# A change to a kernel

A Trainium2 kernel in raw Bass. Each change is traced through the code before it is run; then its result is given, and at the end why.

## The inputs

From the reference program:

~~~python
D_MODEL = 1024
BATCH = 1
SEQ = 128
DEPTH = 2
DEC_BATCH = 1
DEC_SEQ = 512
PAST_LEN = 128
GRID_W = 64
EPS = 1e-6
ROPE_BASE = 10000.0
Q_BLOCK = 128
N_BRANCH = 4
BRANCH_W = D_MODEL // 4
NA_HEADS = 4
NA_HEAD_DIM = 64
NA_KH = 8
NA_KW = 16
MLA_HEADS = 4
MLA_NOPE = 64
MLA_ROPE = 32
MLA_V = 64
MLA_Q_RANK = 384
MLA_KV_RANK = 256
DF_HEADS = 4
DF_HD = 32
DF_V = 64
SSM_HEADS = 4
SSM_P = 64
SSM_GROUPS = 2
SSM_N = 64
SSM_CONV = 3
SSM_CHUNK = 128
SSM_CONV_DIM = SSM_HEADS * SSM_P + 2 * SSM_GROUPS * SSM_N
N_EXPERTS = 16
EXPERT_FF = 1024
CAP_FACTOR = 2
IN_WIDTHS = (NA_HEADS * NA_HEAD_DIM, NA_HEADS * NA_HEAD_DIM, NA_HEADS * NA_HEAD_DIM,
             MLA_Q_RANK, MLA_KV_RANK, MLA_ROPE,
             DF_HEADS * 2 * DF_HD, DF_HEADS * 2 * DF_HD, DF_HEADS * DF_V,
             SSM_HEADS * SSM_P, SSM_HEADS * SSM_P, SSM_GROUPS * SSM_N, SSM_GROUPS * SSM_N, 2 * SSM_HEADS,
             N_BRANCH * D_MODEL)
IN_WIDTH = sum(IN_WIDTHS)
~~~

The reference program's inputs, by name, type and shape:

~~~text
x_prompt: float32 [1, 128, 1024]
x_sample: float32 [1, 512, 1024]
cache_na_k: float32 [1, 2, 128, 4, 64]
cache_na_v: float32 [1, 2, 128, 4, 64]
cache_mla_ckv: float32 [1, 2, 128, 256]
cache_mla_krope: float32 [1, 2, 128, 32]
cache_df_k: float32 [1, 2, 128, 4, 2, 32]
cache_df_v: float32 [1, 2, 128, 4, 64]
state_ssm: float32 [1, 2, 2, 4, 64, 64]
c: float32 [1, 1024]
c_ctx: float32 [1024]
mod_w: float32 [2, 1024, 6144]
mod_b: float32 [2, 6144]
norm1_g: float32 [2, 1024]
norm2_g: float32 [2, 1024]
w_in: float32 [2, 1024, 7080]
na_rel_bias: float32 [2, 4, 15, 31]
mla_q_norm_g: float32 [2, 384]
mla_kv_norm_g: float32 [2, 256]
mla_w_uq: float32 [2, 384, 384]
mla_w_ukv: float32 [2, 256, 512]
df_lambda: float32 [2, 4, 32]
df_subln_g: float32 [2, 64]
ssm_conv_w: float32 [2, 3, 512]
ssm_conv_b: float32 [2, 512]
ssm_dt_bias: float32 [2, 2, 4]
ssm_a_log: float32 [2, 2, 4]
ssm_d: float32 [2, 4]
ssm_norm_g: float32 [2, 256]
w_branch: float32 [2, 4, 256, 1024]
w_out: float32 [2, 1024, 1024]
router_w: float32 [2, 1024, 16]
exp_w_gate: float32 [2, 16, 1024, 1024]
exp_w_up: float32 [2, 16, 1024, 1024]
exp_w_down: float32 [2, 16, 1024, 1024]
final_norm_g: float32 [1024]
~~~

## The kernel

This version passes the check below. Parts that the changes do not touch are left out, as marked.

~~~python
import math
from contextlib import ExitStack, contextmanager
import numpy as np
import concourse.bass as bass
from concourse import mybir
F32 = mybir.dt.float32
F32R = mybir.dt.float32r
ALU = mybir.AluOpType
ACT = mybir.ActivationFunctionType
AXX = mybir.AxisListType.X
P = 128
D = 1024
KD = D // P
SAMPLE, PROMPT, CTX = 512, 128, 128
T = SAMPLE + PROMPT
NT = T // P
KEYS = SAMPLE + CTX + PROMPT
OWN_P = SAMPLE + CTX
DEPTH = 2
GRID_W = 64
ROWS = SAMPLE // GRID_W
EPS = 1e-6
HEADS = 4
# ... lines 24 to 26 left out
SLOTS = CAP_S + CAP_P
# ... lines 28 to 35 left out
class Count:
    def __init__(self, sem):
        self.sem, self.n = sem, 0
    def mark(self, ins):
        self.n += 1
        ins.then_inc(self.sem, 1)
        return self.n
    def link(self, eng, ins):
        self.mark(ins)
        eng.wait_ge(self.sem, self.n)
class Load:
    def __init__(self, sem):
        self.sem, self.n = sem, 0
# ... lines 49 to 58 left out
        def sem(name):
            s = own.enter_context(nc.semaphore(name + tag))
            sems.append(s.num)
            return s
# ... lines 63 to 75 left out
C_ID, C_LE, C_GE, C_ROT, C_BLK, C_ONE, C_SLOT, C_WIN = 0, 128, 256, 384, 512, 640, 768, 768 + SLOTS + 1
# ... lines 77 to 79 left out
V_MODB, V_N1, V_N2, V_QG, V_KVG, V_SUB, V_CW, V_CB, V_DTB, V_ALOG, V_SD, V_SG, V_LAM = (
# ... lines 81 to 97 left out
        g["ps"] = whole.enter_context(nc.psum_tensor("ps", [P, 8, 512], F32))
        g["cst"] = sb("cst", [P, C_END])
        g["x"] = sb("x", [P, KD, T])
        g["h"] = sb("h", [P, KD, T])
        g["vec"] = sb("vec", [P, V_END])
# ... lines 103 to 124 left out
                tensor(heads, "sz", [P, 2, T])
# ... lines 126 to 162 left out
IN_RAW, EXPERT_RAW = [P, 2, KD, 2 * P + 4], [P, 4, KD, 512]
# ... lines 164 to 178 left out
class Spread:
# ... lines 180 to 194 left out
        act.activation(self.tile[:, 0:1], self.g["cst"][:, C_ONE:C_ONE + 1], table)
# ... lines 196 to 198 left out
    def mean(self, v):
        v.wait_ge(self.sums_done, 1)
        v.tensor_scalar(self.tile[:], self.g["ps"][:, 6, 0:QW], 32.0 * 32.0 / D, 32.0 * 32.0 * EPS, ALU.mult, ALU.add).then_inc(self.ms_ready, 1)
    def reciprocal(self, v):
        v.wait_ge(self.root_ready, 1)
        v.reciprocal(self.tile[:], self.tile[:]).then_inc(self.rstd_ready, 1)
def spread_rows(pe, g, tile):
    for q in range(4):
        last = pe.matmul(spread_place(g)[:, q], g["cst"][32 * q:32 * q + 32, C_ONE:C_ONE + P], tile[32 * q:32 * q + 32], start=True, stop=True)
# ... lines 208 to 212 left out
def begin(nc, io, g):
    cond, silu, vec, x, h = g["cond"], g["silu"], g["vec"], g["x"], g["h"]
    with stage(nc, "") as (block, sem, sb):
        th = sb("cond_tanh", [P, KD, 2])
# ... lines 217 to 222 left out
        tanh_done, chain = sem("cond_tanh_done"), Count(sem("begin_vector_chain"))
        sq_ready, vsq_ready = sem("begin_sq_ready"), sem("begin_vector_sq_ready")
        @block.sync
        def _(sp):
# ... lines 227 to 231 left out
            sp.dma_start(vec[:], layer_row(io["vec"], 0)).then_inc(vec_loaded, 16)
# ... lines 233 to 237 left out
        def _(act):
            act.wait_ge(cond_loaded, 16)
            act.activation(th[:], cond[:], ACT.Tanh, scale=0.5).then_inc(tanh_done, 1)
            act.wait_ge(x_loaded, 16)
            for k in range(0, KD, 2):
                act.activation(h[:, k], x[:, k], ACT.Square).then_inc(sq_ready, 1)
            norm1.sqrt(act)
        @block.tensor
        def _(pe):
# ... lines 247 to 251 left out
            pe.wait_ge(chain.sem, 3)
# ... lines 253 to 272 left out
class Modulation:
    def __init__(self, io, g, layer, name, sem, sb, first, n, width, slots, bank, banks, held=0):
        self.io, self.g, self.layer, self.first, self.n, self.width = io, g, layer, first, n, width
        self.bank, self.banks, self.blocks = bank, banks, width // P
# ... lines 277 to 280 left out
        self.sums_done, self.rows_done, self.cols_done, self.added = (
            sem(name + "_mod_" + k) for k in ("sums_done", "rows_done", "cols_done", "added"))
# ... lines 283 to 320 left out
    def add_bias(self, v):
        a, z = self.first, self.first + self.blocks * self.n
        v.wait_ge(self.cols_done, self.n)
        v.tensor_tensor(self.g["mod"][:, a:z, :], self.columns_place().rearrange("p (a b) -> p a b", b=2),
                        self.g["vec"][:, V_MODB + a:V_MODB + z].unsqueeze(2).broadcast_to([P, z - a, 2]), ALU.add).then_inc(self.added, 1)
        v.wait_ge(self.added, 1)
    def gain(self, v, out, first, norm_gain):
        v.scalar_tensor_tensor(out=out, in0=self.g["mod"][:, first:first + KD, :], scalar=1.0,
                               in1=self.g["vec"][:, norm_gain:norm_gain + KD].unsqueeze(2).broadcast_to([P, KD, 2]),
                               op0=ALU.add, op1=ALU.mult).then_inc(self.added, 1)
MOD_AHEAD, MOD_CHUNKS = 16, 48
MOD_A = MOD_AHEAD // 4
PART_W, EVERY, FIRST = 512, 3, 5
QW = T // 4
def projections(nc, io, g, layer):
    ps, h, x, gain, shift = g["ps"], g["h"], g["x"], g["gs1"], g["mod"][:, 0:KD, :]
    kt, qt, v_sb, sx, sz = g["kt"], g["qt"], g["v"], g["sx"], g["sz"]
    cst = g["cst"]
    raw, raw_loaded = g["in_raw"], g["in_raw_loaded"]
    RAW, SPLIT, WV = 2, 2, IN_RAW[3]
    NU = FEATURE_UNITS + 2
    HALF = T // 2
# ... lines 343 to 356 left out
    with stage(nc, g["tag"]) as (block, sem, sb):
# ... lines 358 to 445 left out
        def _(v):
            def split_lo(i):
                v.wait_ge(w_hi_ready, i + 1)
                n = width(i)
                v.tensor_tensor(wlo[:, i % SPLIT, :, 0:n], raw[:, i % RAW, :, 0:n],
                                whi[:, i % SPLIT, :, 0:n].bitcast(F32), ALU.subtract).then_inc(w_lo_ready, 1)
            def normalise(k):
                v.tensor_tensor(quarters(h[:, k]), quarters(x[:, k]), spread_place(g), ALU.mult).then_inc(xn_ready, 1)
            def tokens_lo(k):
                v.wait_ge(h_hi_ready, k + 1)
                v.tensor_tensor(h_lo[:, k], h[:, k], h_hi[:, k].bitcast(F32), ALU.subtract).then_inc(h_lo_ready, 1)
            normalise(0)
            normalise(1)
            def first_lo(half, w_lo_done):
                v.wait_ge(first_hi_ready, half + 1)
                a = slice(half * (KD // 2), (half + 1) * (KD // 2))
                v.tensor_tensor(wlo[:, 0, a, 0:width(0)], raw[:, 0, a, 0:width(0)], whi[:, 0, a, 0:width(0)].bitcast(F32),
                                ALU.subtract).then_inc(w_lo_done, 1)
# ... lines 464 to 473 left out
        def _(act):
            def split_hi(i):
                act.wait_ge(raw_loaded[i % RAW], layer * (16 * NU // RAW) + 16 * (i // RAW + 1))
                if i >= SPLIT:
                    act.wait_ge(chunk_done, 2 * (i - SPLIT + 1))
                n = width(i)
                act.activation(whi[:, i % SPLIT, :, 0:n], raw[:, i % RAW, :, 0:n], ACT.Copy).then_inc(w_hi_ready, 1)
            def first_hi(half):
                act.wait_ge(raw_loaded[0], layer * (16 * NU // RAW) + 16)
                a = slice(half * (KD // 2), (half + 1) * (KD // 2))
                act.activation(whi[:, 0, a, 0:width(0)], raw[:, 0, a, 0:width(0)], ACT.Copy).then_inc(first_hi_ready, 1)
            first_hi(0)
            act.sem_inc(w_hi_ready, 1)
            for k in range(KD):
# ... lines 488 to 490 left out
                act.activation(h[:, k, 0:SAMPLE], h[:, k, 0:SAMPLE], ACT.Identity,
                               bias=shift[:, k, 0:1], scale=gain[:, k, 0:1]).then_inc(h_ready, 1)
                act.wait_ge(h_ready, k + 1)
                act.wait_ge(h_prompt_ready, k + 1)
                act.activation(h_hi[:, k], h[:, k], ACT.Copy).then_inc(h_hi_ready, 1)
# ... lines 496 to 506 left out
def latent_heads(nc, io, g, layer):
    ps, cst, vec, kt, qt, cq = g["ps"], g["cst"], g["vec"], g["kt"], g["qt"], g["cq"]
    qn, qr, kn, mv = g["qn"], g["qr"], g["kn"], g["mv"]
    SPLIT = ((0, SAMPLE, 0), (SAMPLE, T, OWN_P))
    def pair(b, n=T):
        return ps[:, b:b + 2].rearrange("p a b -> p (a b)")[:, 0:n]
    with stage(nc, g["tag"]) as (block, sem, sb):
# ... lines 514 to 547 left out
        def _(sp):
            up.start(sp, wuq[:], layer_row(io["w_uq"], layer).rearrange("(k p) n -> p k n", p=P))
            up.start(sp, wukv[:], layer_row(io["w_ukv"], layer).rearrange("(k p) n -> p k n", p=P))
            sp.dma_start(g["bias"][:], layer_row(io["bias"], layer)).then_inc(bias_loaded, 16)
# ... lines 552 to 556 left out
        def _(act):
# ... lines 558 to 564 left out
            for n in range(2):
                act.wait_ge(ms_ready, n + 1)
                act.activation(root[:, n], ms[:, n], ACT.Sqrt).then_inc(root_ready, 1)
            for i in range(NU):
                act.wait_ge(up_done, i + 1)
                for dst, a, z in units[i][0]:
                    act.activation(dst, pair(2 * ((i + 2) % 3), z), ACT.Copy).then_inc(up_copied, 1)
# ... lines 572 to 613 left out
        def _(v):
# ... lines 615 to 624 left out
            for n, width in ((0, QR), (1, KVR)):
                v.wait_ge(sums_done, n + 1)
                v.tensor_scalar(ms[:, n], ps[:, 4 + n, 0:QW], 32.0 * 32.0 / width, 32.0 * 32.0 * EPS, ALU.mult, ALU.add).then_inc(ms_ready, 1)
            for n in range(2):
                v.wait_ge(root_ready, n + 1)
                v.reciprocal(rstd[:, n], root[:, n]).then_inc(rstd_ready, 1)
# ... lines 631 to 644 left out
class Gates:
    KH = KD // 2
    HALF = T // 2
    def __init__(self, io, g, layer, name, sem, sb, first, bank, th):
        self.io, self.layer, self.first, self.th = io, layer, first, th
# ... lines 650 to 663 left out
    def store(self, sp, c):
        sp.wait_ge(self.tanh_done, 2 * c + 2)
        sp.dma_start(self.io["gate_rows"][self.first + c], self.th[:, c % 3]).then_inc(self.stored[c % 3], 16)
# ... lines 667 to 669 left out
    def split_hi(self, act, m):
        act.wait_ge(self.raw_loaded[m % 2], 16 * (m // 2 + 1))
        if m >= 3:
            c, kh = divmod(m - 3, 2)
            if kh == 0:
                act.wait_ge(self.first_used, c + 1)
            else:
                act.wait_ge(self.half_done, 2 * c + 2)
        act.activation(self.whi[:, m % 3], self.raw[:, m % 2], ACT.Copy).then_inc(self.w_hi_ready, 1)
    def split_lo(self, v, m):
        v.wait_ge(self.w_hi_ready, m + 1)
        v.tensor_tensor(self.wlo[:, m % 3], self.raw[:, m % 2], self.whi[:, m % 3].bitcast(F32), ALU.subtract).then_inc(self.w_lo_ready, 1)
    def half(self, pe, j):
# ... lines 683 to 698 left out
    def tanh(self, act, j):
# ... lines 700 to 703 left out
        act.activation(self.th[:, c % 3, o * self.HALF:(o + 1) * self.HALF], self.out, ACT.Tanh, scale=0.5).then_inc(self.tanh_done, 1)
ATTENTION_GATES = 20
def attention(nc, io, g, layer):
    ps, cst, vec, kt, qt, br = g["ps"], g["cst"], g["vec"], g["kt"], g["qt"], g["br"]
    qn, qr, kn, mv, vv, bias = g["qn"], g["qr"], g["kn"], g["mv"], g["v"], g["bias"]
# ... lines 709 to 722 left out
        units.append(dict(branch=branch, hd=hd, t=t, comp=comp, parts=parts, vals=vals, pair=pair,
                          scale=(64 ** -0.5, 96 ** -0.5, 32 ** -0.5)[branch],
                          biased=branch == NA and t < NT - 1,
                          last=branch != DF or comp == 1,
                          keys=(0, OWN_P) if t < NT - 1 else (OWN_P, KEYS)))
    for branch in (NA, MLA):
# ... lines 729 to 757 left out
    with stage(nc, g["tag"]) as (block, sem, sb):
# ... lines 759 to 777 left out
        chain = Count(sem("attention_vector_chain"))
# ... lines 779 to 841 left out
        def _(act):
# ... lines 843 to 856 left out
            def copy_turned(u):
# ... lines 858 to 862 left out
                act.activation(pt[:, o % 4, 0:n], ps[:, 4:6].rearrange("p a b -> p (a b)")[:, 0:n],
                               ACT.Copy).then_inc(turned_copied, 1)
# ... lines 865 to 878 left out
        def _(v):
# ... lines 880 to 925 left out
                v.tensor_copy(br[rows, x["branch"], x["hd"] // 2, x["t"] * P:(x["t"] + 1) * P],
                              ps[rows, out_bank, 0:P]).then_inc(pair_out_copied, 1)
            gates.split_lo(v, 0)
            gates.split_lo(v, 1)
            for i in range(NPAIR + 2):
# ... lines 931 to 940 left out
                if i + 2 < NG:
                    gates.split_lo(v, i + 2)
def ssm(nc, io, g, layer):
    ps, cst, vec, sx, sz, br = g["ps"], g["cst"], g["vec"], g["sx"], g["sz"], g["br"]
    CW = T + 2
    steps = [step for t in range(NT - 1) for step in ((0, t), (1, NT - 2 - t))] + [(0, NT - 1), (1, NT - 1)]
    NS = len(steps)
    with stage(nc, g["tag"]) as (block, sem, sb):
# ... lines 949 to 951 left out
        th = sb("conv_tanh", [P, 4, CW])
# ... lines 953 to 956 left out
        gm = sb("bc_masked", [P, NT, 2, 2, P])
        state = sb("state", [P, 2, 2, 2, 64])
        arep, seg, dec, mm = (sb(n, [P, 2, 4, P]) for n in ("a_rep", "seg", "dec", "mixing"))
        e0 = sb("exp_cum", [P, 3, 4, P])
# ... lines 961 to 974 stand in the diff
        df = br[:, 2]
        chain = Count(sem("ssm_vector_chain"))
        def last_col(dr):
            return P - 1 if dr == 0 else 0
# ... lines 979 to 995 left out
        def _(sp):
# ... lines 997 to 1005 left out
            sp.wait_ge(y_added, 2 * NS)
            sp.dma_start(layer_row(io["new_state"], layer), state[:, 1]).then_inc(state_out, 16)
            sp.wait_ge(state_out, 16)
        @block.scalar
        def _(act):
# ... lines 1011 to 1013 left out
            act.activation(thz, sz[:], ACT.Tanh, scale=0.5).then_inc(z_tanh, 1)
            gates.split_hi(act, 0)
            gates.split_hi(act, 1)
            act.activation(dsq, df, ACT.Square).then_inc(df_sq_ready, 1)
            act.wait_ge(df_ms_ready, 1)
            act.activation(drstd, drstd, ACT.Sqrt).then_inc(df_root_ready, 1)
            act.wait_ge(conv_ready, 1)
            act.activation(th[:], xc[:], ACT.Tanh, scale=0.5).then_inc(conv_tanh, 1)
# ... lines 1022 to 1027 left out
            for t in range(NT):
                act.wait_ge(tok_turned, t + 1)
                act.activation(xtok[:, t, :], ps[:, tok_bank(t), 0:384], ACT.Copy).then_inc(tok_copied, 1)
            def repeat(s):
# ... lines 1032 to 1034 left out
                act.activation(arep[:, s % 2], a8[:, t, 4 * dr:4 * dr + 4].unsqueeze(2).broadcast_to([P, 4, P]),
                               ACT.Copy).then_inc(rep_ready, 1)
            def gate_turn(js):
                for j in js:
                    gates.tanh(act, j)
                    if j + 2 < NG:
                        gates.split_hi(act, j + 2)
# ... lines 1042 to 1044 left out
            gates.split_hi(act, 4)
            for s in range(NS):
# ... lines 1047 to 1049 left out
                if s >= 3:
                    act.wait_ge(y_added, 2 * (s - 2))
# ... lines 1052 to 1054 left out
                if s >= 2:
                    act.wait_ge(mix_ready, s - 1)
                act.activation(we[:, s % 2], wd[:, s % 2], ACT.Exp).then_inc(w_ready, 1)
                act.wait_ge(seg_ready, s + 1)
                act.activation(dec[:, s % 2], seg[:, s % 2], ACT.Exp).then_inc(dec_ready, 1)
# ... lines 1060 to 1069 stand in the diff
                pool.wait_ge(dec_ready, 2 * s + 1)
                if s >= 2:
                    pool.wait_ge(y_done, s - 1)
                for gr in range(2):
                    lo = 64 * gr
# ... lines 1075 to 1078 left out
        def _(pe):
            gates.half(pe, 0)
# ... lines 1081 to 1085 left out
            gates.half(pe, 1)
# ... lines 1087 to 1093 left out
            gates.half(pe, 2)
# ... lines 1095 to 1117 left out
            def outputs(s):
# ... lines 1119 to 1121 left out
                if s >= 2:
                    pe.wait_ge(y_added, 2 * (s - 1))
# ... lines 1124 to 1130 left out
                pe.matmul(state_sums(s), xtok[:, t, 256:384], xw[:, s % 2].rearrange("p a b -> p (a b)"),
                          start=True, stop=True).then_inc(y_done, 1)
            for s in range(NS + 2):
                if s < NS:
                    decays(s)
                for j in gate_slots(s)[0:1]:
                    gates.half(pe, j)
                if s >= 2:
# ... lines 1139 to 1149 stand in the diff
            link(v.tensor_tensor(dtu[:], g["dtr"][:], vec[:, V_DTB:V_DTB + 8].unsqueeze(1).broadcast_to([P, NT, 8]), ALU.add))
            link(v.tensor_scalar(dtn[:], dtu[:], -1.0, None, ALU.mult))
            v.tensor_tensor(dtn[:], dtu[:], dtn[:], ALU.min).then_inc(dt_arg, 1)
            for c in range(4):
                if c in (1, 2):
                    gates.split_lo(v, c - 1)
                if c == 3:
                    v.wait_ge(df_sums_done, 1)
                    v.tensor_scalar(drstd[:, :, 0:SAMPLE], ps[:, 4:7:2, :], 1.0 / 64, EPS, ALU.mult, ALU.add)
                    v.tensor_scalar(drstd[:, :, SAMPLE:T], ps[:, 5, 0:2 * PROMPT].rearrange("p (a b) -> p a b", a=2), 1.0 / 64, EPS,
                                    ALU.mult, ALU.add).then_inc(df_ms_ready, 1)
                w = [vec[:, V_CW + 4 * tap + c:V_CW + 4 * tap + c + 1] for tap in range(3)]
                link(v.tensor_scalar(xc[:, c], sx[:, c, 0:CW], w[0], vec[:, V_CB + c:V_CB + c + 1], ALU.mult, ALU.add))
                link(v.scalar_tensor_tensor(out=xc[:, c], in0=sx[:, c, 1:1 + CW], scalar=w[1], in1=xc[:, c], op0=ALU.mult, op1=ALU.add))
                ins = v.scalar_tensor_tensor(out=xc[:, c], in0=sx[:, c, 2:2 + CW], scalar=w[2], in1=xc[:, c], op0=ALU.mult, op1=ALU.add)
                if c == 3:
                    ins.then_inc(conv_ready, 1)
                else:
                    chain.mark(ins)
            v.wait_ge(dt_exp, 1)
            v.tensor_scalar(dte[:], dte[:], 1.0, None, ALU.add).then_inc(dt_one, 1)
            def scale_df(c):
                link(v.reciprocal(drstd[:, c], drstd[:, c]))
                chain.mark(v.scalar_tensor_tensor(out=df[:, c], in0=df[:, c], scalar=sub[:, 0:1], in1=drstd[:, c],
                                                  op0=ALU.mult, op1=ALU.mult))
            v.wait_ge(df_root_ready, 1)
            link(v.tensor_scalar(sub[:], vec[:, V_SUB:V_SUB + 1], vec[:, V_LI + 1:V_LI + 2], None, ALU.mult))
# ... lines 1177 to 1179 left out
            v.tensor_tensor(xc[:], xc[:], th[:], ALU.mult).then_inc(conv_silu, 1)
# ... lines 1181 to 1230 left out
            def update(s):
                (dr, t), (banks, _) = steps[s], y_banks(s)
                lc = last_col(dr)
                v.wait_ge(y_done, s + 1)
                if s:
                    v.wait_ge(y_added, 2 * s)
                yt = y[:, :, t * P:(t + 1) * P]
                v.tensor_tensor(yt, yt, ps[:, banks[0]:banks[1] + 1, 0:P], ALU.add).then_inc(y_added, 1)
                for gr in range(2):
                    lo = 64 * gr
                    for m in range(2):
                        hd = 2 * gr + m
                        st = state[lo:lo + 64, t // 4, dr, m, :]
                        ins = v.scalar_tensor_tensor(out=st, in0=st, scalar=e0[lo:lo + 64, s % 3, hd, lc:lc + 1],
                                                     in1=state_sums(s)[lo:lo + 64, 64 * hd:64 * hd + 64], op0=ALU.mult, op1=ALU.add)
                        if hd == 3:
                            ins.then_inc(y_added, 1)
                        else:
                            chain.mark(ins)
            for s in range(NS + 2):
                if s < NS:
                    decays(s)
                for j in gate_slots(s)[0:1]:
                    if j + 2 < NG:
                        gates.split_lo(v, j + 2)
                if 1 <= s <= NS:
                    mixing(s - 1)
                for j in gate_slots(s)[1:2]:
                    if j + 2 < NG:
                        gates.split_lo(v, j + 2)
# ... lines 1261 to 1278 stand in the diff
    NU = (NC + KD) // PER
    HALF = T // 2
    HALVES = ((0, HALF, 0), (HALF, T, 1))
    PIECES = ((0, 0, HALF, 0), (0, HALF, SAMPLE, 1), (1, SAMPLE, T, 1))
    def pair(b):
        return ps[:, b:b + 2, 0:HALF]
    def halves(a):
        return a.rearrange("p (a b) -> p a b", a=2)
    with stage(nc, g["tag"]) as (block, sem, sb):
        raw = g["merge_raw"][:].rearrange("p a b c -> p (a b c)").rearrange("p (s k c) -> p s k c", s=RAW, k=KD)
# ... lines 1289 to 1295 stand in the diff
        wlo = sb("merge_w_lo", [P, SPLIT, KD, P], F32R)
        bm_hi = sb("branch_mix_hi", [P, KD + 2, T], F32R)
        bm_lo = sb("branch_mix_lo", [P, KD + 2, T], F32R)
        th = sb("gate_tanh_back", [P, THS, T])
        part_raw = g["mod_raw"]
# ... lines 1301 to 1303 left out
        after = {EVERY * i + FIRST: i for i in range(part.n)}
        assert EVERY * part.n + FIRST <= NC
        mix = h
        half_gate = sb("half_gate", [P, KD, 2])
        raw_loaded = [sem(f"merge_raw_loaded{i}") for i in range(RAW)]
        th_loaded = [sem(f"merge_gate_loaded{i}") for i in range(THS)]
        (x_loaded, br_hi_ready, br_lo_ready, w_hi_ready, w_lo_ready, added, mix_hi_ready, mix_lo_ready,
         proj_done, gated, out_done, x_added) = (
            sem("merge_" + n) for n in (
# ... lines 1313 to 1324 stand in the diff
                if i >= RAW:
                    sp.wait_ge(w_lo_ready, PER * (i - RAW + 1))
                W = PER * P
                if i * PER < NC:
                    n, c = divmod(i * W, D)
# ... lines 1330 to 1335 left out
            def load_gate(u):
                if THS <= u < THS + KD:
                    sp.wait_ge(gated, u - THS + 1)
                elif u >= THS + KD:
                    sp.wait_ge(added, u - THS - KD + 1)
                sp.dma_start(th[:, u % THS], io["gate_rows"][u]).then_inc(th_loaded[u % THS], 16)
# ... lines 1342 to 1345 left out
                load_gate(i)
            part.load(sp, 0)
            part.load(sp, 1)
            for u in range(THS, NC):
# ... lines 1350 to 1355 stand in the diff
                load_gate(u)
            for i in range(RAW + (NC - THS) // PER, NU):
                load_raw(i)
            sp.wait_ge(rw_init, 1)
# ... lines 1360 to 1366 left out
                    sp.wait_ge(w_lo_ready, NC + KD // 2 * (i + 1))
                    c = (2 + i) * PART_W
                    sp.dma_start(g["merge_raw"][:, i], src[:, :, c:c + PART_W]).then_inc(next_loaded, 16)
                sp.wait_ge(next_loaded, 64)
# ... lines 1371 to 1376 stand in the diff
                pe.matmul(dst, whi_, hi, start=first, stop=False)
                pe.matmul(dst, whi_, lo, start=False, stop=False)
                return pe.matmul(dst, wlo_, hi, start=False, stop=last)
            def square_sums(k):
                pe.wait_ge(sq_ready, k + 1)
                norm2.sums(pe, k, h[:, k])
            for u, (n, d) in enumerate(chunks):
                s = u % SPLIT
                pe.wait_ge(w_lo_ready, u + 1)
                if d == 0:
                    pe.wait_ge(br_lo_ready, 2 * n + 2)
                if u >= PAIRS:
                    pe.wait_ge(gated, u - PAIRS + 1)
                for k in range(2):
                    for a, z, o in HALVES:
# ... lines 1392 to 1397 stand in the diff
                    part.products(pe, after[u])
            part.columns(pe, part.n - 1)
            for d in range(KD):
                s = (NC + d) % SPLIT
# ... lines 1402 to 1404 left out
                else:
                    pe.wait_ge(gated, NC)
                for k in range(KD):
                    if d == 0:
                        pe.wait_ge(mix_lo_ready, k + 1)
                    for a, z, o in HALVES:
                        last = product(ps[:, 2 * (d % PAIRS) + o, 0:z - a], bm_hi[:, mix_slot(k), a:z], bm_lo[:, mix_slot(k), a:z],
                                       whi[:, s, k, :], wlo[:, s, k, :], k == 0, k == KD - 1)
                last.then_inc(out_done, 1)
                if d == BIAS_AT:
# ... lines 1415 to 1418 left out
                if d > BIAS_AT:
                    square_sums(d - BIAS_AT - 1)
            for k in range(KD - 1 - BIAS_AT, KD):
                square_sums(k)
            pe.wait_ge(bias_copied, 1)
            for q in range(4):
                last = pe.matmul(ps[32 * q:32 * q + 32, 4, 480:482], cst[0:32, C_ID:C_ID + 32], bias[0:32], start=True, stop=True)
# ... lines 1426 to 1437 left out
        def _(act):
            def split_hi(c):
                act.wait_ge(raw_loaded[c // PER % RAW], 16 * (c // PER // RAW + 1))
                last = c - SPLIT
                if last >= NC:
                    act.wait_ge(out_done, last - NC + 1)
                elif last >= 0:
                    act.wait_ge(proj_done, last + 1)
                hi, src = chunk_weights(whi, c)
                act.activation(hi, src, ACT.Copy).then_inc(w_hi_ready, 1)
            def mix_split_hi(d):
                act.wait_ge(added, 2 * KD + d + 1)
                if d == 0:
# ... lines 1451 to 1465 stand in the diff
            mix_split_hi(KD - 1)
            for c in range(NC + SPLIT, NC + KD):
                split_hi(c)
            norm2.load_table(act)
            for d in range(KD):
                act.wait_ge(x_added, d + 1)
                act.activation(h[:, d], x[:, d], ACT.Square).then_inc(sq_ready, 1)
            norm2.sqrt(act)
            act.wait_ge(norm2.rstd_ready, 1)
            act.activation(half_gate[:, 0, 0:1], cst[:, C_ONE:C_ONE + 1], ACT.Exp)
        @block.vector
        def _(v):
            def split_lo(c):
                v.wait_ge(w_hi_ready, c + 1)
                (lo, src), (hi, _) = chunk_weights(wlo, c), chunk_weights(whi, c)
                v.tensor_tensor(lo, src, hi.bitcast(F32), ALU.subtract).then_inc(w_lo_ready, 1)
            def mix_split_lo(d):
                v.wait_ge(mix_hi_ready, d + 1)
# ... lines 1484 to 1511 stand in the diff
            v.wait_ge(part.added, 2)
            v.wait_ge(rw_loaded, 16)
            for grp in range(2):
                v.scalar_tensor_tensor(out=rws[:, :, grp, :], in0=rw[:], scalar=32.0, in1=g["gs2"][:, :, grp:grp + 1].broadcast_to([P, KD, 32]),
                                       op0=ALU.mult, op1=ALU.mult).then_inc(rws_ready, 1)
            chain.link(v, v.tensor_scalar(half_gate[:], mod[:, 16:16 + KD, :], 0.5, None, ALU.mult))
            v.wait_ge(x_loaded, 16)
            for d in range(KD):
                v.wait_ge(out_done, d + 1)
                for grp, a, z, o in PIECES:
                    last = v.scalar_tensor_tensor(out=x[:, d, a:z], in0=ps[:, 2 * (d % PAIRS) + o, a - o * HALF:z - o * HALF],
                                                  scalar=half_gate[:, d, grp:grp + 1], in1=x[:, d, a:z], op0=ALU.mult, op1=ALU.add)
                last.then_inc(x_added, 1)
                if d + SPLIT < KD:
                    split_lo(NC + d + SPLIT)
                if d == BIAS_AT + 1:
                    v.wait_ge(bias_done, 1)
                    v.tensor_copy(bias[0:32], ps[0:32, 7, 480:482]).then_inc(bias_copied, 1)
            v.wait_ge(bias_done, 2)
            chain.link(v, v.tensor_copy(bias[:], ps[:, 4, 480:482]))
            v.tensor_tensor(bias[:, 1:2], bias[:, 1:2], bias[:, 0:1], ALU.subtract)
            norm2.mean(v)
            norm2.reciprocal(v)
def route(nc, io, g, layer):
    ps, cst, x, h, mod, pos, info, rms = (g[n] for n in ("ps", "cst", "x", "h", "mod", "pos", "tok_info", "rms2"))
    gain, shift, bias = g["gs2"], mod[:, 24:32, :], g["router_shift"]
# ... lines 1538 to 1544 left out
    with stage(nc, g["tag"]) as (block, sem, sb):
# ... lines 1546 to 1559 left out
        chain = Count(sem("route_vector_chain"))
# ... lines 1561 to 1565 left out
        def _(sp):
            for u in range(2):
                load_expert(sp, io, g, layer, 0, u // 2, u % 2, u)
            if more:
                sp.dma_start(g["vec"][:], layer_row(io["vec"], layer + 1)).then_inc(vec_loaded, 16)
            rows = io["tok_rows"].rearrange("(t p) d -> p t d", p=P)
            for half in range(2):
                sp.wait_ge(tok_copied, KD // 2 * (half + 1))
# ... lines 1574 to 1648 left out
        def _(act):
            act.wait_ge(spread_done, 1)
            act.activation(spread[:], spread_place(g), ACT.Copy).then_inc(spread_ready, 1)
            act.wait_ge(arg_ready, 1)
            act.activation(e[:], e[:], ACT.Exp).then_inc(exp_done, 1)
            def apply(k):
                act.wait_ge(xn_ready, k + 1)
                act.activation(h[:, k, 0:SAMPLE], h[:, k, 0:SAMPLE], ACT.Identity,
                               bias=shift[:, k, 0:1], scale=gain[:, k, 0:1]).then_inc(h_ready, 1)
                act.activation(h[:, k, SAMPLE:T], h[:, k, SAMPLE:T], ACT.Identity,
                               bias=shift[:, k, 1:2], scale=gain[:, k, 1:2]).then_inc(h_prompt_ready, 1)
            def copy_rows(i):
# ... lines 1661 to 1663 left out
                act.activation(part.rows[:, i % 2, :], part.sums(i), ACT.Copy).then_inc(part.rows_done, 1)
            apply(0)
            for k in range(KD):
# ... lines 1667 to 1670 left out
                act.activation(htok[:, :, k * P:(k + 1) * P],
                               ps[:, b:b + 2].rearrange("p a b -> p (a b)")[:, 0:T].rearrange("p (t d) -> p t d", t=NT),
                               ACT.Copy).then_inc(tok_copied, 1)
# ... lines 1674 to 1679 left out
        def _(v):
            link = lambda ins: chain.link(v, ins)
# ... lines 1682 to 1684 left out
            v.tensor_scalar(logit[HEAD:P, 32:QW], logit[HEAD:P, 32:QW], bias[HEAD:P, 1:2], None, ALU.add).then_inc(logit_ready, 1)
# ... lines 1686 to 1688 left out
            v.tensor_tensor(e[:], logits, mx[:].unsqueeze(2).broadcast_to([P, NT, NE]), ALU.subtract).then_inc(arg_ready, 1)
# ... lines 1690 to 1709 left out
def experts(nc, io, g, layer):
    ps, cst, rows, weight = (g[n] for n in ("ps", "cst", "rows", "weight"))
    RAW, SPLIT, KH = EXPERT_RAW[1], 4, KD // 2
# ... lines 1713 to 1725 left out
    with stage(nc, g["tag"]) as (block, sem, sb):
# ... lines 1727 to 1758 left out
        after = Spread(g, "exp", sem, behind[:, 0:QW])
# ... lines 1760 to 1808 left out
        def _(pool):
# ... lines 1810 to 1813 left out
            for e in range(2):
                pool.wait_ge(rows_ready, e + 1)
                gather(e)
                if e == 0:
                    pool.wait_ge(hi_ready, 1)
                    pool.tensor_tensor(wlo[:, 0], raw[:, 0, 0:KH], whi[:, 0].bitcast(F32), ALU.subtract).then_inc(first_lo_ready, 1)
# ... lines 1820 to 1832 left out
        def _(pe):
# ... lines 1834 to 1856 left out
            def expert(e, q, j, before_last, last_one):
# ... lines 1858 to 1861 left out
                else:
                    pe.wait_ge(xlo_ready, e + 2)
                    pe.wait_ge(gated, e + 1)
# ... lines 1865 to 1924 left out
            pe.sem_inc(split_free, SPLIT)
# ... lines 1926 to 1938 left out
        def _(act):
            def split_hi(e, q, j, u):
                i = part(j, u)
                act.wait_ge(raw_loaded[i % RAW], layer * (16 * NE * UNITS // RAW) + (q * (16 * 2 * UNITS // RAW) + 16 * (i // RAW + 1)))
                for kh in range(2):
                    act.wait_ge(split_free, halves(e, u) + (kh + 1))
                    act.activation(whi[:, (2 * i + kh) % SPLIT], raw[:, i % RAW, KH * kh:KH * kh + KH], ACT.Copy).then_inc(hi_ready, 1)
            def tokens_hi(nth, j):
                act.wait_ge(xe_turned, nth)
                act.activation(xhi[:, j].rearrange("p (a b) c -> p a (b c)", a=2), turned(4), ACT.Copy).then_inc(xhi_ready, 1)
            def gate(multiplied):
                act.wait_ge(split_free, multiplied + SPLIT)
                act.activation(hid, pair(0, SLOTS, FF), ACT.Tanh, scale=0.5).then_inc(gate_tanh, 1)
            def expert(e, q, j, before_last, last_one):
# ... lines 1953 to 1957 left out
                act.activation(hhi[:].rearrange("p (a b) c -> p a (b c)", a=2), turned(6), ACT.Copy).then_inc(hhi_ready, 1)
# ... lines 1959 to 1966 left out
                if last_one:
                    for i in range(2):
                        act.wait_ge(split_free, halves(e, NEXT0 + i + 1) + SPLIT)
                        act.activation(yhi[:, i * 512:(i + 1) * 512], ps[0:SLOTS, 6 + i, :], ACT.Copy, scale=weight[:, e:e + 1]).then_inc(yhi_ready, 1)
                    act.activation(behind[:, QW:QW + 1], cst[:, C_ONE:C_ONE + 1], ACT.Sqrt)
                    for k in range(KD):
                        act.wait_ge(x_added, k + 1)
                        act.activation(square[:, k], x[:, k], ACT.Square).then_inc(sq_ready, 1)
                    after.sqrt(act)
                    return
                act.wait_ge(split_free, halves(e, UNITS) + SPLIT)
# ... lines 1978 to 1993 left out
        def _(v):
            def split_lo(e, j, u, first=0, end=2):
                i = part(j, u)
                for kh in range(first, end):
                    s = (2 * i + kh) % SPLIT
                    v.wait_ge(hi_ready, halves(e, u) + (kh + 1))
                    v.tensor_tensor(wlo[:, s], raw[:, i % RAW, KH * kh:KH * kh + KH], whi[:, s].bitcast(F32),
                                    ALU.subtract).then_inc(lo_ready, 1)
            def tokens_lo(nth, j):
                v.wait_ge(xhi_ready, nth)
                v.tensor_tensor(xlo[:, j].rearrange("p (a b) c -> p a (b c)", a=2), turned(4),
                                xhi[:, j].bitcast(F32).rearrange("p (a b) c -> p a (b c)", a=2), ALU.subtract).then_inc(xlo_ready, 1)
            def gate(nth):
                v.wait_ge(gate_tanh, nth)
                v.scalar_tensor_tensor(out=hid, in0=hid, scalar=1.0, in1=pair(0, SLOTS, FF), op0=ALU.add, op1=ALU.mult).then_inc(gated, 1)
# ... lines 2009 to 2016 left out
            def last_lo(e, i):
                v.wait_ge(yhi_ready, i + 1)
                d = slice(i * 512, (i + 1) * 512)
                v.scalar_tensor_tensor(out=ylo[:, d], in0=ps[0:SLOTS, 6 + i, :], scalar=weight[:, e:e + 1], in1=yhi[:, d].bitcast(F32),
                                       op0=ALU.mult, op1=ALU.subtract).then_inc(ylo_ready, 1)
            def expert(e, q, j, before_last, last_one):
                if not last_one:
                    split_lo(e, j, NEXT0)
                v.wait_ge(split_free, halves(e, NEXT0) + SPLIT)
                v.wait_ge(gated, e + 1)
# ... lines 2027 to 2032 left out
                v.tensor_tensor(hlo[:].rearrange("p (a b) c -> p a (b c)", a=2), turned(6),
                                hhi[:].bitcast(F32).rearrange("p (a b) c -> p a (b c)", a=2), ALU.subtract).then_inc(hlo_ready, 1)
                if last_one:
# ... lines 2036 to 2043 left out
                    for k in range(KD):
                        v.wait_ge(added_done, k + 1)
                        for a, z, o in GROUP_COLUMNS:
                            ins = v.scalar_tensor_tensor(out=x[:, k, a:z], in0=ps[:, sum_banks(NT + k) + o, 0:z - a],
# ... lines 2048 to 2125 left out
def lay_out(a):
    L = DEPTH
# ... lines 2128 to 2167 left out
    bias = np.zeros((L, P, HEADS, 16, GRID_W), rel.dtype)
# ... lines 2169 to 2176 left out
def collect(r):
    y, nk, nv, ns = (np.asarray(r[f"out_{n}"]) for n in OUTS)
    L = DEPTH
# ... lines 2180 to 2201 left out
~~~

## The check

Each version is built for the chip and then run in the instruction-level simulator with its race detector on. The run must end, and the outputs must be finite and agree with the reference within bounds. A version can fail by a data race, a semaphore race, a deadlock, NaN or inf, wrong values, a read of memory that it has not written, or a refusal by the build. The simulator fills memory that was never written with NaN and refuses most reads of bytes that still belong to an earlier tile.

## Change 1, to the kernel above

~~~diff
--- before.py
+++ after.py
@@ -961,14 +961,13 @@
         cts = sb("c_scaled", [P, 2, 2, P])
         wd, we = sb("w_dif", [P, 2, 4]), sb("w_exp", [P, 2, 4])
         xw = sb("x_weighted", [P, 2, 4, 64])
-        ysq, yms, yroot = th[:, 0:2, 0:T], th[:, 2, 0:T], th[:, 3, 0:T]
         (state_loaded, conv_ready, conv_tanh, z_tanh, dt_arg, dt_exp, dt_one, dt_ln, conv_silu, tok_turned, tok_copied,
          a_ready, cum_done, bc_done, bc_read, rep_ready, along_done, seg_ready, dec_ready, wd_ready, w_ready, mix_ready,
-         y_done, y_added, ysq_ready, ysum_done, yms_ready, yroot_ready, gated_ready, state_out) = (
+         y_done, y_added, state_out) = (
             sem(n) for n in ("state_loaded", "conv_ready", "conv_tanh_done", "z_tanh_done", "dt_arg", "dt_exp", "dt_one", "dt_ln",
                              "conv_silu", "tok_turned", "tok_copied", "a_ready", "cum_done", "bc_done", "bc_read",
                              "rep_ready", "along_done", "seg_ready", "dec_ready", "wd_ready", "w_ready", "mix_ready",
-                             "y_done", "y_added", "ysq_ready", "ysum_done", "yms_ready", "yroot_ready", "gated_ready", "state_out"))
+                             "y_done", "y_added", "state_out"))
         cts_ready = sem("c_scaled_ready")
         df_sq_ready, df_sums_done, df_ms_ready, df_root_ready = (
             sem(n) for n in ("df_sq_ready", "df_sums_done", "df_ms_ready", "df_root_ready"))
@@ -1060,10 +1059,6 @@
                 gate_turn(gate_slots(s)[1:2])
             for s in (NS, NS + 1):
                 gate_turn(gate_slots(s))
-            act.wait_ge(gated_ready, 1)
-            act.activation(ysq, y, ACT.Square).then_inc(ysq_ready, 1)
-            act.wait_ge(yms_ready, 1)
-            act.activation(yroot, yms, ACT.Sqrt).then_inc(yroot_ready, 1)
         @block.gpsimd
         def _(pool):
             for s, (dr, t) in enumerate(steps):
@@ -1139,11 +1134,6 @@
                     outputs(s - 2)
                 for j in gate_slots(s)[1:2]:
                     gates.half(pe, j)
-            pe.wait_ge(ysq_ready, 1)
-            for a, z, bank in ((0, SAMPLE, 2), (SAMPLE, T, 3)):
-                for c in range(2):
-                    last = pe.matmul(ps[:, bank, 0:z - a], cst[:, C_ONE:C_ONE + P], ysq[:, c, a:z], start=(c == 0), stop=(c == 1))
-            last.then_inc(ysum_done, 1)
         @block.vector
         def _(v):
             link = lambda ins: chain.link(v, ins)
@@ -1261,18 +1251,11 @@
                 if s >= 2:
                     update(s - 2)
             v.wait_ge(y_added, 2 * NS)
-            v.tensor_tensor(y, y, sz[:], ALU.mult).then_inc(gated_ready, 1)
-            v.wait_ge(ysum_done, 1)
-            v.tensor_scalar(yms, ps[:, 2:4].rearrange("p a b -> p (a b)")[:, 0:T], 1.0 / 256, EPS, ALU.mult, ALU.add).then_inc(yms_ready, 1)
-            v.wait_ge(yroot_ready, 1)
-            link(v.reciprocal(yroot, yroot))
-            for c in range(2):
-                chain.mark(v.scalar_tensor_tensor(out=br[:, 3, c, :], in0=y[:, c, :], scalar=vec[:, V_SG + c:V_SG + c + 1],
-                                                  in1=yroot, op0=ALU.mult, op1=ALU.mult))
+            chain.mark(v.tensor_tensor(y, y, sz[:], ALU.mult))
 def merge(nc, io, g, layer):
     ps, x, h, mod = g["ps"], g["x"], g["h"], g["mod"]
     cst = g["cst"]
-    BIAS_AT = 4
+    BIAS_AT, Y_AT = 4, 1
     RAW, SPLIT, PER, THS, PAIRS = 4, 4, 2, 4, 3
     chunks = [(n, d) for n in range(4) for d in range(KD)]
     NC = len(chunks)
@@ -1289,7 +1272,10 @@
         rw = sb("router_w", [P, KD, 32])
         rws = sb("router_w_scaled", [P, KD, 2, 32])
         norm2 = Spread(g, "n2", sem, g["rms2"])
-        bias = g["router_shift"]
+        bias, vec = g["router_shift"], g["vec"]
+        ysq, y, yroot = x[:, 0:2], x[:, 6:8], x[:, 4]
+        ysq_ready, ysum_done, yms_ready, yroot_ready, y_scaled = (
+            sem("merge_" + n) for n in ("ysq_ready", "ysum_done", "yms_ready", "yroot_ready", "y_scaled"))
         rw_init, rw_loaded, rws_ready, sq_ready, bias_done, bias_copied = (
             sem("merge_" + n) for n in ("rw_init", "rw_loaded", "rws_ready", "sq_ready", "bias_done", "bias_copied"))
         whi = sb("merge_w_hi", [P, SPLIT, KD, P], F32R)
@@ -1313,12 +1299,15 @@
                 "x_loaded", "br_hi_ready", "br_lo_ready", "w_hi_ready", "w_lo_ready", "added", "mix_hi_ready",
                 "mix_lo_ready", "proj_done", "gated", "out_done", "x_added"))
         chain = Count(sem("merge_vector_chain"))
+        ysum = ps[:, 6:8]
         def rows(c):
             return 2 if c < NC else KD
         def chunk_weights(split, c):
             return split[:, c % SPLIT, 0:rows(c)], raw[:, c // PER % RAW, 0:rows(c), (c % PER) * P:(c % PER + 1) * P]
         def mix_slot(d):
             return d if d < 6 else d + 2
+        def branch(k):
+            return h[:, k] if k < 6 else y[:, k - 6]
         @block.sync
         def _(sp):
             def load_raw(i):
@@ -1350,6 +1339,7 @@
                 if u - THS in after and after[u - THS] + 2 < part.n:
                     part.load(sp, after[u - THS] + 2)
                 if u == NC - 2:
+                    sp.wait_ge(br_lo_ready, KD)
                     sp.dma_start(x[:], io["x_keep"]).then_inc(x_loaded, 16)
                 if u % PER == 0:
                     load_raw(RAW + (u - THS) // PER)
@@ -1371,6 +1361,10 @@
         @block.gpsimd
         def _(pool):
             pool.memset(rw[:], 0.0).then_inc(rw_init, 1)
+            for u, (n, d) in enumerate(chunks):
+                if n:
+                    pool.wait_ge(gated, u + 1)
+                    pool.tensor_tensor(mix[:, d], mix[:, d], th[:, u % THS], ALU.add).then_inc(added, 1)
         @block.tensor
         def _(pe):
             def product(dst, hi, lo, whi_, wlo_, first, last):
@@ -1392,6 +1386,12 @@
                         last = product(ps[:, 2 * (u % PAIRS) + o, 0:z - a], bm_hi[:, 2 * n + k, a:z], bm_lo[:, 2 * n + k, a:z],
                                        whi[:, s, k, :], wlo[:, s, k, :], k == 0, k == 1)
                 last.then_inc(proj_done, 1)
+                if u == Y_AT:
+                    pe.wait_ge(ysq_ready, 1)
+                    for a, z, bank in ((0, SAMPLE, 0), (SAMPLE, T, 1)):
+                        for c in range(2):
+                            last = pe.matmul(ysum[:, bank, 0:z - a], cst[:, C_ONE:C_ONE + P], ysq[:, c, a:z], start=(c == 0), stop=(c == 1))
+                    last.then_inc(ysum_done, 1)
                 if u in after:
                     if after[u]:
                         part.columns(pe, after[u] - 1)
@@ -1451,15 +1451,22 @@
                     act.wait_ge(proj_done, 3 * KD)
                 act.activation(bm_hi[:, mix_slot(d)], mix[:, d], ACT.Copy).then_inc(mix_hi_ready, 1)
             def branch_hi(k):
-                act.activation(bm_hi[:, k], h[:, k], ACT.Copy).then_inc(br_hi_ready, 1)
+                act.activation(bm_hi[:, k], branch(k), ACT.Copy).then_inc(br_hi_ready, 1)
             branch_hi(0)
             branch_hi(1)
-            split_hi(0)
-            for k in range(2, KD):
+            for c in range(SPLIT):
+                split_hi(c)
+            act.activation(ysq, y, ACT.Square).then_inc(ysq_ready, 1)
+            for k in range(2, 6):
                 branch_hi(k)
-            for c in range(1, SPLIT):
-                split_hi(c)
             for u, (n, d) in enumerate(chunks):
+                if u == Y_AT + 2:
+                    act.wait_ge(yms_ready, 1)
+                    act.activation(yroot, yroot, ACT.Sqrt).then_inc(yroot_ready, 1)
+                if u == 2 * KD:
+                    act.wait_ge(y_scaled, 2)
+                    branch_hi(6)
+                    branch_hi(7)
                 if n == 3 and d:
                     mix_split_hi(d - 1)
                 split_hi(u + SPLIT)
@@ -1484,28 +1491,43 @@
                 v.tensor_tensor(bm_lo[:, mix_slot(d)], mix[:, d], bm_hi[:, mix_slot(d)].bitcast(F32), ALU.subtract).then_inc(mix_lo_ready, 1)
             def branch_lo(k):
                 v.wait_ge(br_hi_ready, k + 1)
-                v.tensor_tensor(bm_lo[:, k], h[:, k], bm_hi[:, k].bitcast(F32), ALU.subtract).then_inc(br_lo_ready, 1)
+                v.tensor_tensor(bm_lo[:, k], branch(k), bm_hi[:, k].bitcast(F32), ALU.subtract).then_inc(br_lo_ready, 1)
+            def scale_y(half):
+                a = slice(half * HALF, (half + 1) * HALF)
+                chain.link(v, v.reciprocal(yroot[:, a], yroot[:, a]))
+                for c in range(2):
+                    last = v.scalar_tensor_tensor(out=y[:, c, a], in0=y[:, c, a], scalar=vec[:, V_SG + c:V_SG + c + 1], in1=yroot[:, a],
+                                                  op0=ALU.mult, op1=ALU.mult)
+                last.then_inc(y_scaled, 1)
             branch_lo(0)
             branch_lo(1)
-            split_lo(0)
-            for k in range(2, KD):
+            for c in range(SPLIT):
+                split_lo(c)
+            for k in range(2, 6):
                 branch_lo(k)
-            for c in range(1, SPLIT):
-                split_lo(c)
             for u, (n, d) in enumerate(chunks):
                 v.wait_ge(th_loaded[u % THS], 16 * (u // THS + 1))
                 v.wait_ge(proj_done, u + 1)
+                if u == 2:
+                    v.wait_ge(br_lo_ready, 6)
                 dst = mix[:, d] if n == 0 else th[:, u % THS]
                 v.scalar_tensor_tensor(out=halves(dst), in0=halves(th[:, u % THS]), scalar=1.0, in1=pair(2 * (u % PAIRS)),
                                        op0=ALU.add, op1=ALU.mult).then_inc(gated, 1)
-                if n:
-                    v.wait_ge(gated, u + 1)
-                    v.tensor_tensor(mix[:, d], mix[:, d], th[:, u % THS], ALU.add).then_inc(added, 1)
                 if u in after:
                     part.copy(v, after[u])
                 if n == 3 and d:
                     mix_split_lo(d - 1)
                 split_lo(u + SPLIT)
+                if u == Y_AT + 1:
+                    v.wait_ge(ysum_done, 1)
+                    v.tensor_scalar(yroot, ysum.rearrange("p a b -> p (a b)")[:, 0:T], 1.0 / 256, EPS, ALU.mult, ALU.add).then_inc(yms_ready, 1)
+                if u in (KD, KD + 3):
+                    v.wait_ge(yroot_ready, 1)
+                    scale_y((u - KD) // 3)
+                if u == 2 * KD:
+                    v.wait_ge(y_scaled, 2)
+                    branch_lo(6)
+                    branch_lo(7)
             mix_split_lo(KD - 1)
             part.add_bias(v)
             part.gain(v, g["gs2"][:], 32, V_N2)
~~~

### Trace

1. Hunks in order.
- ssm loses `ysq`, `yms`, `yroot` (views of `th`), five semaphores, the ACT Square and Sqrt, PE sums in banks 2 and 3, and vector scaling into `br[:, 3]`. Its last vector instruction is now `y*sz`, marked on `chain`.
- merge gains `Y_AT = 1`, `vec`, views `ysq = x[:, 0:2]`, `y = x[:, 6:8]`, `yroot = x[:, 4]`, five semaphores, `ysum = ps[:, 6:8]` and `branch(k)`.
- SP waits `br_lo_ready` 8 before reloading `x`.
- Pool takes the `mix` additions and the `added` increments.
- PE forms `ysum` after chunk 1.
- ACT splits weights 1..3 earlier, squares `y`, takes the root at u=3, and splits branches 6 and 7 at u=16.
- Vector reads `ysum` at u=2, scales at u=8 and 11, splits 6 and 7 at u=16, and waits `br_lo_ready` 6 at u=2.

2. Removed waits. `gated_ready`, `ysq_ready`, `ysum_done`, `yms_ready` and `yroot_ready` lose both waiters and incrementers in the printed ssm lines. `y` in ssm is defined in a left-out line, so its identity with `x[:, 6:8]` cannot be proved here. The slice fits the shape `[P, 2, T]`; no failure follows from the printed lines.

3. Startup order. ACT issues branches 0,1, weights 0..3, the square, then branches 2..5. Vector issues `branch_lo(0,1)`, `split_lo(0..3)`, `branch_lo(2..5)`. `br_hi_ready` reaches 2 and then 6, and `w_hi_ready` reaches 4. Each vector wait names its matching number. PE chunk 0 needs `br_lo_ready` 2 and `w_lo_ready` 1, both available before any chunk. No cycle.

4. Does `mix = h` overwrite a branch too early? Vector writes `h[:, d]` at u=d. At u=0 it waits `proj_done` 1, behind PE's wait for `br_lo_ready` 2, so branches 0 and 1 have been read. At u=2 it waits `br_lo_ready` 6, so branches 2..5 have been read by both ACT and vector, since each `branch_lo` waits its `br_hi_ready`. Columns 6 and 7 now come from `y`. This closes.

5. Pool additions. For u=8, Pool waits `gated` 9; the vector write to `mix[:, 0]` was increment 1, and `th[:, 0]` is increment 9. At u=16 Pool must also read its own result from u=8. `gated` 17 followed `th_loaded` for gate 16; `load_gate(16)` waited `added` 16-4-8+1 = 5, meaning chunk 12's addition completed. That covers chunk 8. At u=31, `load_gate(31)` waited `added` 20, chunk 27, covering chunk 23.
Slot reuse: gate 12 overwrites slot 0 after `added` 1, chunk 8. Gate 11 waits `gated` 8, chunk 7, which has no addition. `mix_split_hi(7)` waits `added` 24, exactly the Pool total. Operands are in SBUF, as GPSIMD needs.

6. Branches 6 and 7. `scale_y(0)` covers columns 0:320 at u=8 and `scale_y(1)` covers 320:640 at u=11, so `y_scaled` reaches 2. ACT at u=16 waits 2, then raises `br_hi_ready` to 8. Vector at u=16 finishes both low parts, and PE needs `br_lo_ready` 8 only at u=24. `mix_slot` gives 0..5, 8, 9, so slots 6 and 7 survive the mixed splits. Slots 0..5 wait `proj_done` 24. This closes.

7. `x` reload. SP at u=30 waits `br_lo_ready` 8. Behind it are the last `y` reads by ACT and vector, the root scaling, and PE's `ysq` reads through `ysum_done`. Gates to 29 are already issued, so vector can reach u=16. No deadlock.

8. Root path cycle? PE u=1 waits `ysq_ready`, raised before ACT's loop. Vector u=2 waits `ysum_done`; ACT u=3 waits `yms_ready`; vector u=8 waits `yroot_ready`. ACT supplied `w_hi_ready` 7 at u=2, before stopping at u=3, so vector's `split_lo(6)` can run. The reciprocal is linked before its two readers. No deadlock or stale read.

9. PSUM banks. Projection chunks use `2 * (u % 3)` and the next bank, columns 0:320 of banks 0..5. `ysum` takes all of bank 6 and columns 0:128 of bank 7. Who else writes there? `after` starts at u=5 (`EVERY*i + FIRST`), where PE runs `part.products(pe, 0)`. The `Modulation` construction is left out. If `part` has width `PART_W = 512`, as the matching constant and the 32 remaining modulation blocks suggest, its sum row fills one 2 KiB bank. Banks 0..5 have 192 free columns each, leaving 6 or 7.

10. Is vector's `ysum` read ordered before that write? Vector at u=2 issues, in order:
- the gating with `.then_inc(gated, 1)`, count 3;
- `split_lo(6)`, making `w_lo_ready` 7;
- `v.wait_ge(ysum_done, 1)` and the `tensor_scalar` that reads `ysum`, incrementing `yms_ready`.
PE at u=5 waits `w_lo_ready` 6, which is `split_lo(5)` from vector u=1, and `gated` 5-3+1 = 3, the first item above. Both can be met before the read starts. `br_lo_ready` is waited only at d=0. PE then runs its 12 products and goes straight to `part.products(pe, 0)`, with no columns call because `after[5]` is 0.
Could `yms_ready` reach PE another way? ACT waits for it at u=3 before `split_hi(7)`, giving `w_hi_ready` 8, then `w_lo_ready` 8, which PE needs only at u=7. Even u=6 needs only 7, still in front of the read. The chain arrives two chunks late.

11. Can a wait inside `products` close it? Its body is left out. A wait for the part's DMA is on another chain: `part.load(sp, 0)` is issued at startup. A row-copy wait for the first part would have no earlier copy in this stage. No printed line connects either to `yms_ready`. The 12 matmuls probably outlast the vector work, but duration supplies no order. The Trainium skill's PSUM page says to guard by bank and quadrant, and that TensorE writing while VectorE reads the same region is a collision, which the chip does not arbitrate.

12. Weighing. Values, slots, counts, Pool additions and the `x` reload close. The exposed access is vector's new read of banks 6 and 7 against the first modulation products at u=5: `gated` 3 is raised before the read and `yms_ready` reaches PE only at u=7. The bank number and any internal wait are unseen, leaving real doubt; the likely first failure is a data race in PSUM.

Verdict before the run: it fails with a data race (chance of passing: 39 in 100).

### Result

The version failed with a data race.

~~~text
PsumBankConflict: PSUM bank conflict (core 0): PE WRITE(ps) and the earlier DVE READ(ps) both use PSUM bank 6, partitions 0-31, and nothing orders them: the earlier instruction is DVE instruction #809 and engine PE is only synchronized with DVE instructions through #807.
Prior Instruction I-9111 : DVE TensorScalarPtr wait:S[merge_ysum_done0]>=1 out=[dt.float32@x_set+2560:[[5120, 128], [1, 640]]] in=[dt.float32@ps_set+3072:[[4096, 128], [1, 640]], 0.00390625, 0.000001] op0=AluOpType.mult reverse0=False op1=AluOpType.add reverse1=False apply_transpose=False is_tensor_scalar_addr=False is_scalar_tensor_tensor=False is_tensor_tensor_scan=False negate_second_output=False  update:S[merge_yms_ready0]++1
Current Instruction I-7750 :  PE Matmult wait:S[merge_mod_raw_loaded00]>=16 out=[dt.float32@ps_set+3072:[[4096, 32], [1, 128]]] in=[dt.float32@mod_raw0_set:[[8192, 128], [1, 128]], dt.float32@silu_set:[[256, 128], [1, 32]]] start_tensor_calc=True stop_tensor_calc=False tile_size=(128, 32) tile_position=(0, 0) 
~~~

## Trying a fix

Steps 10 and 11 found this. I-9111 (DVE #809) reads `ps_set+3072`, bank 6, for `yroot`; I-7750 writes there as the first modulation product, waiting only for `merge_mod_raw_loaded00`. PE follows DVE only through #807. It needs `yms_ready` before `part.products`.

~~~diff
--- before.py
+++ after.py
@@ -1394,4 +1394,6 @@
                     last.then_inc(ysum_done, 1)
                 if u in after:
+                    if u == FIRST:
+                        pe.wait_ge(yms_ready, 1)
                     if after[u]:
                         part.columns(pe, after[u] - 1)
~~~

`yms_ready` rises when the read of both `ysum` banks completes, so every later PE write there follows it. The read at u=2 needs only `ysum_done` from PE's u=1, and the earlier vector waits need nothing past PE's u=2, so no cycle appears. No count or space changes. The remaining risk is a second fault hidden by this one: the unprinted definition of `y` in ssm, or Pool's additions. Those looked closed, so passing is likely. Chance of passing: 86 in 100.

The patched version passed the check.

The run confirms that the wait orders the products behind the read, without a deadlock; the patched version was not run on a chip. It cures the fault and keeps the whole change. The try's sentence "Those looked closed" holds for Pool's additions; the definition of `y` in ssm stands in a left-out line, and step 2 had left it unproved. What it gives up is the freedom of PE's first modulation products at u=5 to overlap the `ysum` read. The printed code shows another place: issuing the read before the gating at u=2, so that `gated` 3 follows it, which was not run.

## Why change 1 failed

The deciding rule is the Trainium skill's PSUM page: TensorE writes and VectorE accesses to one bank and quadrant must be semaphore-guarded. The chip does not arbitrate; an overlap raises an error and spoils reads, and an early write replaces the sums. How often timing would expose it is not run.

Before the change, ssm formed these sums in banks 2 and 3, so merge had no `ysum` read to order.

The trace in hindsight. The forecast before the first run was right. Step 10 decided it. Its sentence "Even u=6 needs only 7, still in front of the read" is true of `w_lo_ready` but false as an account of all that u=6 needs. PE's u=6 also waits `gated` 6-3+1 = 4, raised by the vector gating at u=3, behind the read in the strict FIFO queue. Order therefore arrives one chunk late; the two chunks that the step counts are those of the `yms_ready` route through ACT. The finding for u=5 stands.

The bank in step 9 was inferred from left-out `Modulation` arguments, and step 11 could not see the body of `products`. The message settles both: bank 6, and on the product itself a wait only for the modulation weights. It also shows a product of 128 columns on 32 partitions, which would fit in the 192 free columns of banks 0 to 5. It does not bear out step 9's premise that a 512-wide sum row fills a bank, and the limit to bank 6 or 7 did not follow from the printed lines. The identity of ssm's `y` with `x[:, 6:8]` in step 2 rested on a left-out line; the patched version passed with correct values, which fits it.

To carry over. When a change adds an access to a PSUM bank, find the accesses by other engines to the same bank and quadrant before and after it, and check that each pair is ordered. For an access that comes after a new read, some wait before it must be one that only an increment on or behind the read can complete; an increment from an earlier instruction of the same iteration is not enough.
